# A change to a kernel

A Trainium2 kernel in raw Bass. Each change is traced through the code before it is run; then its result is given, and at the end why.

## The inputs

From the reference program:

~~~python
D_MODEL = 1024
BATCH = 1
SEQ = 512
DEPTH = 2
N_EVEN = (DEPTH + 1) // 2
N_ODD = DEPTH // 2
POOL_WINDOWS = (2, 4, 8, 16)
POOL_GROUPS = 4
POOL_WIDTH = D_MODEL // 2
POOL_GDIM = POOL_WIDTH // POOL_GROUPS
SGU_GROUPS = 4
SGU_WIDTH = D_MODEL // 2
SGU_GDIM = SGU_WIDTH // SGU_GROUPS
SGU_CHUNK = 128
EVEN_IN = POOL_WIDTH + 2 * SGU_WIDTH
EVEN_MIX = POOL_WIDTH + SGU_WIDTH
NSA_HEADS = 8
NSA_KV_GROUPS = 2
NSA_HPG = NSA_HEADS // NSA_KV_GROUPS
NSA_HEAD_DIM = 64
NSA_WIDTH = NSA_HEADS * NSA_HEAD_DIM
NSA_KV_WIDTH = NSA_KV_GROUPS * NSA_HEAD_DIM
CMP_BLOCK = 32
CMP_STRIDE = 16
CMP_HIDDEN = 128
SEL_BLOCK = 64
SEL_TOPK = 16
WINDOW = 512
Q_BLOCK = 128
FORCE_SCORE = 1.0e4
ROPE_THETA = 500000.0
ROPE_DIM = NSA_HEAD_DIM // 4
RET_HEADS = 4
RET_HEAD_DIM = 128
RET_WIDTH = RET_HEADS * RET_HEAD_DIM
RET_CHUNK = 128
RET_THETA = 10000.0
ODD_IN = NSA_WIDTH + 6 * NSA_KV_WIDTH + 3 * NSA_HEADS + 4 * RET_WIDTH
ODD_MIX = NSA_WIDTH + RET_WIDTH
NEG_INF = -1.0e30
SEG = 128
def setup_inputs(seed=0):
    out = dict(first_inputs(seed))
    for name, value in second_inputs(seed + 1).items():
        if name != "x":
            out[name + "_2"] = value
    return out
def setup_inputs(seed=0):
    import zlib
    import numpy as np
    out = dict(_drawn_inputs(seed))
    spreads = {}
    factors = {'ev_sgu_ln_b': 4.5,
     'od_cmp_k_pos': 8.0,
     'attn_norm_2': 3.878,
     'out_norm_dil_2': 5.611,
     'out_norm_fox_2': 5.974,
     'ffn_norm_2': 7.216,
     'b_router_group_2': 8.0,
     'b_router_expert_2': 8.0,
     'final_norm_2': 2.728}
    for name, (base, spread) in spreads.items():
        noise = np.random.default_rng([zlib.crc32(name.encode()), seed]).standard_normal(out[name].shape)
        drawn = base * np.exp(spread * noise) if base else spread * noise
        out[name] = __import__('jax').numpy.asarray(drawn.astype(out[name].dtype))
    for name, factor in factors.items():
        out[name] = (out[name] * factor).astype(out[name].dtype)
    return out
~~~

## The kernel

This version passes the check below. Parts that the changes do not touch are left out, as marked.

~~~python
import numpy as np
from contextlib import ExitStack
import concourse.bass as bass
from concourse import mybir
fp32 = mybir.dt.float32
fp32r = mybir.dt.float32r
bf16 = mybir.dt.bfloat16
i32 = mybir.dt.int32
ALU = mybir.AluOpType
ACT = mybir.ActivationFunctionType
AX = mybir.AxisListType
P = 128
# ... lines 13 to 37 left out
QA_, KA_, VA_, QF_, KF_, VF_, FP_ = 0, 512, 1024, 1536, 2048, 2560, 3072
TW = 640
class Chain:
    def __init__(self, eng, sem, base=0):
        self.eng, self.sem, self.n = eng, sem, base
# ... lines 43 to 47 left out
def program(nc, a, out):
# ... lines 49 to 52 left out
    with ctx:
# ... lines 54 to 72 left out
        ST = nc.alloc_sbuf_tensor_at("ST", [P, 2112], fp32, offset=ST_AT)
# ... lines 74 to 82 left out
        ident = sb("ident", [P, P])
# ... lines 84 to 91 left out
        PB = ctx.enter_context(nc.psum_tensor("PB", [P, 8, 512], fp32))
# ... lines 93 to 112 left out
        def split_chunk(eng, name, n, it=0):
            c, o = chunks[n], (n % 3) * WR
            raw, high = slice(o, o + c["words"]), slice(o + HW, o + HW + c["words"])
            if name == "act":
                eng.wait_ge(ring_full[n % 3], it * 32 + c["value"])
                nc.scalar.activation(RING_R[:, high], RING[:, raw], ACT.Copy).then_inc(s_whi, 1)
# ... lines 119 to 142 left out
        class Sig:
            def __init__(self, name, total):
                if name not in shared:
                    shared[name] = [sem(name), 0]
                self.sem, self.base = shared[name]
                shared[name][1] += total
            def at(self, v):
                return self.sem, v + self.base
        class Norm:
# ... lines 152 to 165 left out
            def squares(self, act, m):
# ... lines 167 to 170 left out
                for i, (c0, c1) in enumerate(self.parts):
# ... lines 172 to 177 left out
            def scale(self, act, m):
                if self.deferred:
                    return
                for i, (c0, c1) in enumerate(self.parts):
                    act.wait_ge(*self.rec.at(m * len(self.parts) + i + 1))
                    nc.scalar.activation(Y[:, m, c0:c1], self.src[:, m, c0:c1], ACT.Copy,
                                         scale=stat[:, 32 + 8 * i + m:33 + 8 * i + m]).then_inc(self.xn.sem, 1)
            def high(self, act, m):
                for u in (2 * m, 2 * m + 1):
                    act.wait_ge(*self.raw.at(u + 1))
                    nc.scalar.activation(self.place(HTH, u), RAW[:, u % 2, :].rearrange("p (a b) -> p a b", a=4),
                                         ACT.Copy).then_inc(self.hi.sem, 1)
# ... lines 190 to 223 left out
            def turn(self, pe, m):
                if self.deferred and self.src_by_tile:
                    pe.wait_ge(self.ready[0][m], 16)
                elif self.normed and not self.deferred:
# ... lines 228 to 230 left out
                for hf in range(2):
# ... lines 232 to 234 left out
                    for k in range(4):
                        t = nc.tensor.transpose(PB[:, u % 4, k * P:(k + 1) * P],
                                                (self.src if self.deferred else Y)[:, m, (4 * hf + k) * P:(4 * hf + k + 1) * P], ident[:])
# ... lines 238 to 240 left out
        class Proj:
            def __init__(self, name, norm, w, width, dst, fn, paired=None, order=None, banks=8):
                self.name, self.norm, self.dst, self.fn, self.paired, self.banks = name, norm, dst, fn, paired, banks
                self.cols = [(c, min(c + 512, width)) for c in range(0, width, 512)]
# ... lines 245 to 249 left out
                for j, (c0, c1) in enumerate(self.cols):
# ... lines 251 to 268 left out
            def pe(self, pe, between=None):
                for j, (c0, c1) in enumerate(self.cols):
# ... lines 271 to 292 left out
            def wait_cols(self, eng, n):
                for e in ("act", "dve"):
                    eng.wait_ge(*self.out[e].at(sum(w[0] == e for w in self.who[:MT * n])))
            def taken(self, eng, name, j, m, dst, src, func):
# ... lines 297 to 301 left out
                elif self.norm.deferred:
# ... lines 303 to 306 left out
            def take(self, eng, name, after=None, before=None):
                for j, (c0, c1) in enumerate(self.cols):
# ... lines 309 to 311 left out
                    for m in range(MT):
                        u = MT * j + m
                        e, func = self.fn(u)
                        if e != name:
                            continue
# ... lines 317 to 324 left out
            def take_steps(self, eng, name, steps):
                last = len(self.cols) - 1
                for j, (c0, c1) in enumerate(self.cols):
# ... lines 328 to 349 left out
        class Down:
# ... lines 351 to 423 left out
            def split_hidden(self, eng, name, j):
                f, o = self.ffn, 2 * (j % 4)
                z = Z[:, 2 * j * 512:(2 * j + 2) * 512].rearrange("p (a t) -> p a t", a=2)
                if name == "act":
                    eng.wait_ge(*f.hid.at(3 + 2 * j + 2))
                    eng.wait_ge(*(f.rows01.at(1) if j == 0 else f.um.at(FT) if j < 4 else self.free.at(j - 3)))
                    nc.scalar.activation(HTH[:, o:o + 2, :], z, ACT.Copy).then_inc(self.xhi.sem, 1)
# ... lines 431 to 693 left out
        def ev_gates(pe):
            pe.wait_ge(s_ev, 16 * 8)
            for g in range(4):
                t = nc.tensor.transpose(PB[:, 0, g * P:(g + 1) * P], sguW[:, g, :], ident[:])
# ... lines 698 to 729 left out
            def at(*calls):
                def go(pe):
                    for f, g in calls:
                        f(pe, g)
                return go
# ... lines 735 to 737 left out
        def ev_last_pe(pe):
            p_ev.wait_all(pe)
            for g in range(4):
                for i in range(MT):
                    t = nc.tensor.transpose(PB[:, 4 + g, i * P:(i + 1) * P], Ze[:, i, 512 + g * P:512 + (g + 1) * P], ident[:])
                t.then_inc(e_um.sem, 1)
        def even_act(act):
# ... lines 745 to 747 left out
            def diff(g):
# ... lines 749 to 751 left out
                nc.scalar.activation(diffT[:, g % 2, :], PB[:, 1 + g % 2, :], ACT.Copy).then_inc(e_ds.sem, 1)
            def pooled(g):
                act.wait_ge(*e_pm.at(g + 1))
                nc.scalar.activation(mixed[:, g, :], PB[:, 3, :], ACT.Copy, scale=pscale[:, g:g + 1]).then_inc(e_ya.sem, 1)
            def at(*calls):
                return lambda: [f(g) for f, g in calls]
# ... lines 758 to 762 left out
            for k in range(4):
                act.wait_ge(*e_ya.at(k + 1))
                nc.scalar.activation(HTH[:, k, :], mixed[:, k, :], ACT.Copy).then_inc(e_hi, 1)
            split_to(act, "act", d_ev.n0 + 2)
            for k in range(4, KT):
                act.wait_ge(*e_yb.at(k - 3))
                nc.scalar.activation(HTH[:, k, :], mixed[:, k, :], ACT.Copy).then_inc(e_hi, 1)
# ... lines 770 to 828 left out
        alt = lambda u: ("dve", None) if u % 2 == 0 else ("act", ACT.Copy)
# ... lines 830 to 932 left out
        def ret_pool_scaled(pool):
            for i, (rope, base) in enumerate(((RET_Q, RQ_), (RET_K, RK_))):
# ... lines 935 to 948 left out
        def ret_turn(pe, h):
# ... lines 950 to 955 left out
            for i, base in enumerate((RQ_, RK_)):
                for m in range(MT):
                    t = nc.tensor.transpose(PB[:, i, m * P:(m + 1) * P], Zo[:, m, base + h * RD:base + (h + 1) * RD], ident[:])
# ... lines 959 to 989 left out
        def ret_qT(h):
            nc.scalar.wait_ge(*t_mm.at(2 * h + 1))
            nc.scalar.activation(rqk_T[h % 2][0], PB[:, 0, :], ACT.Copy).then_inc(t_ev.sem, 1)
# ... lines 993 to 995 left out
        def ret_states(h):
            nc.scalar.wait_ge(*t_s.at(2 * h + 2))
            nc.scalar.activation(Rstate, PB[:, 3, 0:(MT - 1) * RD].rearrange("p (m d) -> p m d", d=RD), ACT.Copy).then_inc(r_st.sem, 1)
# ... lines 999 to 1002 left out
        def ret_taken(h):
            nc.scalar.wait_ge(*t_o.at(h + 1))
            nc.scalar.activation(ret_rows(h), PB[:, 2, :].rearrange("p (m d) -> p m d", m=MT), ACT.Copy).then_inc(r_oe.sem, 1)
# ... lines 1006 to 1048 left out
        PRn = [dead[s][:, 0:1024].rearrange("p (a n) -> p a n", a=2) for s in range(2)]
        PTn = [dead[2 + s][:, 0:1024].rearrange("p (a n) -> p a n", a=2) for s in range(2)]
        def turn_queries(pe, c):
# ... lines 1052 to 1059 left out
            for m in range(MT):
                t = nc.tensor.transpose(PB[:, c, m * P:(m + 1) * P], Zo[:, m, c * P:(c + 1) * P], ident[:])
            t.then_inc(a_qm, 1)
        def queries_act(c):
            nc.scalar.wait_ge(a_qm, c + 1)
            nc.scalar.activation(qTn[:, c, :], PB[:, c, :], ACT.Copy, scale=0.125).then_inc(a_qe, 1)
# ... lines 1066 to 1069 left out
        def turn_keys(pe):
            roped(pe, ROPE_KS)
            pe.wait_ge(c_b, 4)
            for r, base in enumerate((KS_, KW_)):
                for m in range(MT):
                    t = nc.tensor.transpose(PB[:, r, m * P:(m + 1) * P], Zo[:, m, base:base + P], ident[:])
# ... lines 1076 to 1080 left out
        def cmp_turn(pe, i):
# ... lines 1082 to 1087 left out
            for g in range(2):
                for m in range(MT):
                    rows = Zo[:, m, base + g * DH:base + (g + 1) * DH]
                    n = P if m < MT - 1 else P - 1
                    nc.tensor.transpose(PB[0:DH, g, m * P + 1:m * P + 1 + n], rows[0:n, :], ident[0:n, 0:n])
                    t = nc.tensor.matmul(PB[DH:P, g, m * P:(m + 1) * P], rows, ident[:], start=True, stop=True)
# ... lines 1094 to 1140 left out
            def at(*calls):
                def go(pe):
                    for f, x in calls:
                        f(pe, x)
                return go
# ... lines 1146 to 1201 left out
            def head2():
                ret_masked(2)
                ret_kT(3)
                ret_normed(0)
                ret_stats(1)
            def head3():
                rope_dve(dve, ch, 6, (ROPE_Q,), rtmp)
                ret_masked(3)
                ret_normed(1)
                ret_stats(2)
            def head3_out():
                queries_dve(1)
                ret_normed(2)
                ret_stats(3)
            p_od.take_steps(dve, "dve", {(1, 0): lambda: angles_dve(dve, ch), (2, 0): rope_kw_rq, (3, 0): rope_rk,
                                         (4, 0): rope_kc_ks, (4, 1, 1): lambda: cmp_blocks(1), (5, 0): lambda: (keys_dve(), first_head()),
                                         (5, 1, 1): head1, (5, 1, 3): head2, (6, 0): head3, (6, 1, 1): head3_out,
                                         (6, 1, 3): lambda: queries_dve(3)})
            ret_normed(3)
        NSA = [(c, i, r) for c in range(4) for i in range(MT) for r in range(2)]
        NU = len(NSA)
        Y_SEQ = [0, 4, 5, 1, 6, 7, 2, 3]
        RET_AT = {11: 4, 13: 5, 19: 6, 21: 7}
        OUT_AT = {9: 0, 17: 1, 25: 2}
        CMP_AT = {5: 0, 7: 1}
        SPLIT_AT = {14: 1, 22: 2}
        Pc = WK[:, 1024:2048].rearrange("p (a n) -> p a n", a=2)
        PTc = WK[:, 2048:3072].rearrange("p (a n) -> p a n", a=2)
        y_mm = sem("ret_yT_mm")
        y_hi = Sig("attn_y_high", KT)
        y_lo = Sig("attn_y_low", KT)
        a_cs = sem("cmp_attn_mm")
        a_ce = sem("cmp_exp")
        a_cr = sem("cmp_softmax_steps")
        a_cp = sem("cmp_PT")
        a_s = Sig("attn_scores", NU)
        a_mx = Sig("attn_max", 2 * NU)
        SLIDE = T + (MT - 1) * P
        slide = WK[:, 0:SLIDE]
        a_ex = Sig("attn_exp", 2 * NU)
        a_t = Sig("attn_PT_mm", 2 * NU)
        a_pa = Sig("attn_PT_head0", NU)
        a_pb = Sig("attn_PT_head1", NU)
        a_o = Sig("attn_out_mm", 4)
        a_r = Sig("attn_scale", NU)
        a_n0 = Sig("attn_rows_head0", NU // 2)
# ... lines 1248 to 1253 stand in the diff
                w = width(u)
                if u >= 2:
                    pe.wait_ge(*a_ex.at(2 * u - 2))
                for a in range(2):
                    h = slice(a * DH, (a + 1) * DH)
                    t = nc.tensor.matmul(PB[:, 2 * (u % 2) + a, 0:w], qTn[h, c, i * P:(i + 1) * P], kTn[h, r, 0:w],
                                         start=True, stop=True)
                t.then_inc(a_s.sem, 1)
# ... lines 1262 to 1269 stand in the diff
                q = slice(c * NQ, (c + 1) * NQ)
                for a in range(2):
                    t = nc.tensor.matmul(PB[a * DH:(a + 1) * DH, 6 + c % 2, :], vcc[q, a, :], PTc[q, a, :],
                                         start=(c > 0), stop=(c == 0))
                return t
            def values(u):
                c, i, r = NSA[u]
                if u % 8 == 0 and c:
                    if c >= 2:
                        pe.wait_ge(*y_lo.at(3 * (c - 1)))
                    cmp_values(c)
                pe.wait_ge(*a_pa.at(u + 1))
                pe.wait_ge(*a_pb.at(u + 1))
                nb = width(u) // P
                for b in range(nb):
                    for a in range(2):
                        v0 = (VS_, VW_)[r] + a * DH
                        t = nc.tensor.matmul(PB[a * DH:(a + 1) * DH, 6 + c % 2, i * P:(i + 1) * P], Zo[:, b, v0:v0 + DH],
                                             PTn[u % 2][:, a, b * P:(b + 1) * P], start=False,
                                             stop=(c > 0 and u % 8 == 7 and b == nb - 1))
                if u % 8 == 7:
                    if c == 0:
                        t = cmp_values(0)
                    t.then_inc(a_o.sem, 1)
            def turn_cmp(a):
                pe.wait_ge(a_cr, 6 + a)
                for i in range(MT):
                    t = nc.tensor.transpose(PB[:, 7, i * P:(i + 1) * P], Pc[:, a, i * P:(i + 1) * P], ident[:])
                t.then_inc(a_cs, 1)
            def turn_ret(k, bank):
                pe.wait_ge(t_y, MT)
                pe.wait_ge(*y_lo.at(Y_SEQ.index(k)))
                for m in range(MT):
                    t = nc.tensor.transpose(PB[:, bank, m * P:(m + 1) * P], Y[:, m, k * P:(k + 1) * P], ident[:])
                t.then_inc(y_mm, 1)
            pe.wait_ge(a_qe, 2)
            pe.wait_ge(a_qd, 2)
            scores(0)
            scores(1)
            p_od.wait_all(pe)
            for a in range(2):
                nc.tensor.matmul(PB[:, 4 + a, :], ident_b[:], cmask_b[:].unsqueeze(2).to_broadcast([P, MT, 4, NQ]),
                                 start=True, stop=False)
            for i in range(MT):
                for c in range(4):
                    for a in range(2):
                        h = slice(a * DH, (a + 1) * DH)
                        t = nc.tensor.matmul(PB[:, 4 + a, (4 * i + c) * NQ:(4 * i + c + 1) * NQ], qTn[h, c, i * P:(i + 1) * P],
                                             kcT[h, :], start=False, stop=(i == MT - 1 and c == 3))
            t.then_inc(a_cs, 1)
            nc.tensor.matmul(PB[:, 6, :], zero_b[:], causal_b[:].unsqueeze(1).to_broadcast([P, MT, P]), start=True, stop=False)
            pe.wait_ge(a_cr, 2)
# ... lines 1322 to 1328 stand in the diff
                        pe.wait_ge(a_cp, 1)
                    turn_cmp(CMP_AT[u])
# ... lines 1331 to 1336 stand in the diff
        def y_low(dve, k, bank):
            dve.wait_ge(*y_hi.at(Y_SEQ.index(k) + 1))
            nc.vector.tensor_tensor(HTL[:, k, :], PB[:, bank, :], HTH[:, k, :].bitcast(fp32), ALU.subtract).then_inc(y_lo.sem, 1)
        def nsa_act(act):
            def exps(u):
                act.wait_ge(*a_mx.at(2 * u + 2))
                if u >= 2:
                    act.wait_ge(*a_t.at(2 * u - 2))
                for a in range(2):
                    nc.scalar.activation(PRn[u % 2][:, a, 0:width(u)], PB[:, 2 * (u % 2) + a, 0:width(u)], ACT.Exp,
                                         bias=nmax[:, u % 2, a:a + 1], scale=-1.0,
                                         accum_out=nden[:, u // 2 % 4, u % 2, a:a + 1]).then_inc(a_ex.sem, 1)
            exps(0)
            for u in range(NU):
                if u + 1 < NU:
                    exps(u + 1)
                if u == 1:
                    act.wait_ge(a_cr, 2)
                    nc.scalar.activation(WK[:, 1024:2048], WK[:, 1024:2048], ACT.Exp).then_inc(a_ce, 1)
                if u in CMP_AT:
                    act.wait_ge(a_cs, CMP_AT[u] + 2)
                    nc.scalar.activation(PTc[:, CMP_AT[u], :], PB[:, 7, :], ACT.Copy).then_inc(a_cp, 1)
                if u in OUT_AT:
                    act.wait_ge(*a_o.at(OUT_AT[u] + 1))
                    y_high(act, OUT_AT[u], 6 + OUT_AT[u] % 2)
                if u in RET_AT:
                    act.wait_ge(y_mm, RET_AT[u] - 3)
                    y_high(act, RET_AT[u], 6 if u < 16 else 7)
                if u in SPLIT_AT:
# ... lines 1366 to 1372 stand in the diff
            def maxima(u):
                dve.wait_ge(*a_s.at(u + 1))
                w, x = width(u), (MT - 1 - NSA[u][1]) * P
                for a in range(2):
                    s = PB[:, 2 * (u % 2) + a, 0:w]
                    nc.vector.tensor_tensor_reduce(s, s, slide[:, x:x + w], -1.0, 3.0e38, ALU.add, ALU.min, nmax[:, u % 2, a:a + 1]
                                                   ).then_inc(a_mx.sem, 1)
            def normed(u):
                dve.wait_ge(*a_ex.at(2 * u + 2))
                nc.vector.reciprocal(nosc[:, u % 4, 0:2], nden[:, u // 2 % 4, u % 2, :]).then_inc(a_r.sem, 1)
                dve.wait_ge(*a_r.at(u + 1))
                if width(u) > 2 * P:
                    rows_scaled(nc.vector, u, 0).then_inc(a_n0.sem, 1)
            dve.wait_ge(s_ret, 32)
            maxima(0)
            maxima(1)
            dve.wait_ge(a_cs, 1)
            cs = PB[:, 4:6, :].rearrange("p a (j n) -> p a j n", n=NQ)
            nc.vector.tensor_reduce(cmax[:], cs, AX.X, ALU.max, negate=True).then_inc(a_cr, 1)
            dve.wait_ge(a_cr, 1)
            dve.wait_ge(*t_gn.at(RH))
            nc.vector.tensor_tensor(Pc.rearrange("p a (j n) -> p a j n", n=NQ), cs,
                                    cmax[:].unsqueeze(3).to_broadcast([P, 2, 16, NQ]), ALU.add).then_inc(a_cr, 1)
            for u in range(NU):
                normed(u)
                if u + 2 < NU:
                    maxima(u + 2)
                if u == 2:
                    dve.wait_ge(a_ce, 1)
                    nc.vector.tensor_reduce(cden[:], Pc.rearrange("p a (j n) -> p a j n", n=NQ), AX.X, ALU.add).then_inc(a_cr, 1)
                    dve.wait_ge(a_cr, 3)
                    nc.vector.reciprocal(cden[:], cden[:]).then_inc(a_cr, 1)
                    dve.wait_ge(a_cr, 4)
                    dve.wait_ge(o_gate, 2)
                    nc.vector.tensor_tensor(cden[:], cden[:], cgate[:].rearrange("p a i c -> p a (i c)"), ALU.mult).then_inc(a_cr, 1)
                if u - 1 in OUT_AT:
                    y_low(dve, OUT_AT[u - 1], 6 + OUT_AT[u - 1] % 2)
                if u - 1 in RET_AT:
                    y_low(dve, RET_AT[u - 1], 6 if u < 17 else 7)
                if u - 1 in SPLIT_AT:
# ... lines 1413 to 1419 stand in the diff
            if a == 0 and width(u) > 2 * P:
                return a_n0.at(wide)
            return a_n1.at(2 * (u + 1) - wide - (1 if a == 0 else 0))
        def rows_scaled(eng, u, a):
            c, i, r = NSA[u]
            p = PRn[u % 2][:, a, 0:width(u)]
            g = 12 * a + 3 * c + 1 + r
            return eng.tensor_scalar(p, p, nosc[:, u % 4, a:a + 1], gate_s[:, i, g:g + 1], ALU.mult, ALU.mult)
        def nsa_pool(pool):
            for u in range(NU):
                pool.wait_ge(*a_r.at(u + 1))
                if width(u) <= 2 * P:
                    rows_scaled(nc.gpsimd, u, 0).then_inc(a_n1.sem, 1)
                rows_scaled(nc.gpsimd, u, 1).then_inc(a_n1.sem, 1)
                if u in (2, 4):
                    a = u // 2 - 1
                    pool.wait_ge(a_cr, 5)
                    p = Pc[:, a, :].rearrange("p (j n) -> p j n", n=NQ)
                    nc.gpsimd.tensor_tensor(p, p, cden[:, a, :].unsqueeze(2).to_broadcast([P, 16, NQ]), ALU.mult).then_inc(a_cr, 1)
                if 5 <= u < 5 + MT:
                    ret_gate_pool(pool, u - 5)
        def y_ready(eng, k):
            eng.wait_ge(*y_lo.at(Y_SEQ.index(k) + 1))
        d_od = Down("od_out", KT, a["od_w_out"][0], 2, y_ready, order=Y_SEQ, ready_m=lambda eng, m: eng.wait_ge(*y_lo.at(KT)))
        n4 = Norm("n4", X, d_od.ready(), [(0, D)], gain=3)
        f1 = GateUp("ffn1", n4, a["ffn_w_gate"][1], a["ffn_w_up"][1])
        d_f1 = Down("ffn1_down", FT, a["ffn_w_down"][1], 3, ffn=f1)
        n5 = Norm("n5", X, d_f1.ready(), [(0, D)], gain=4, deferred=True)
        Z2 = Z[:, 0:MT * W2].rearrange("p (m n) -> p m n", m=MT)
        Z2 = Z[:, 0:MT * W2].rearrange("p (m n) -> p m n", m=MT)
        turned_in = lambda base: [Z2[:, m, base:base + 512] for m in range(MT)]
        qk_T = [WK[:, 0:2048].rearrange("p (c t) -> p c t", c=4), turned_in(KA_), turned_in(QA_), turned_in(KF_)]
        kdT, qdT, kfT, qfT = [[t[:, c, :] for c in range(4)] if i == 0 else t for i, t in enumerate(qk_T)]
        T_SETS = [(KA_, kdT, 1.0), (QA_, qdT, 0.125), (KF_, kfT, 1.0), (QF_, qfT, 0.125)]
        PR2 = ST[:, 0:2048].rearrange("p (s a n) -> p s a n", s=2, a=2)
        PT2 = turned_in(QF_)
        PT2 = [[PT2[2 * s + a].rearrange("p (k n) -> p k n", k=4) for a in range(2)] for s in range(2)]
        JUNK = WK[:, 2048:3072]
        rb = sb("rb", [NH * 4, NH])
# ... lines 1459 to 1480 left out
        def forget_split_act():
            nc.scalar.wait_ge(s_2, 16 * 3)
            nc.scalar.wait_ge(b_dr, 16)
            nc.scalar.activation(fp_h, fp_raw, ACT.Copy).then_inc(g_w, 1)
# ... lines 1485 to 1497 left out
        def rstd_diagonals(pool):
            for m in range(MT):
                pool.wait_ge(*n5.rec.at(m + 1))
                nc.gpsimd.tensor_scalar(Y[:, 0, m * P:(m + 1) * P], ident[:], stat[:, 32 + m:33 + m], ones[:, 0:1],
# ... lines 1502 to 1505 left out
        def turn_pe(s):
            def go(pe):
# ... lines 1508 to 1513 left out
                for c in range(4):
                    for m in range(MT):
                        t = nc.tensor.transpose(PB[:, c, m * P:(m + 1) * P], Z2[:, m, base + c * P:base + (c + 1) * P], ident[:])
                    t.then_inc(q_mm2, 1)
            return go
        def turn_take(s):
            def go(eng):
                base, dst, scale = T_SETS[s]
                act = eng is nc.scalar
                for c in ((0, 2) if act else (1, 3)):
                    eng.wait_ge(q_mm2, 4 * s + c + 1)
                    if act:
                        nc.scalar.activation(dst[c], PB[:, c, :], ACT.Copy, scale=scale).then_inc(q_te["act"], 1)
# ... lines 1527 to 1540 left out
            ch.add(nc.vector.scalar_tensor_tensor(ltT, lfT, -1.0, lfT, ALU.mult, ALU.min))
            ch.add(nc.vector.tensor_scalar(lfT, lfT, 0.0, None, ALU.min))
            dve.wait_ge(g_ex, 2)
            ch.wait()
            ch.add(nc.vector.tensor_tensor(lfT, leT, lfT, ALU.subtract))
            dve.wait_ge(g_z, 1)
            ch.wait()
            ch.add(nc.vector.tensor_tensor_scan(ltT, lfT, lzT, 0.0, ALU.add, ALU.add))
        g_z = sem("forget_zeros")
        def forget_act():
            act = nc.scalar
            act.wait_ge(g_ch, 4)
            nc.scalar.activation(leT, ltT, ACT.Exp).then_inc(g_ex, 1)
            act.wait_ge(g_ex, 1)
            nc.scalar.activation(leT, leT, ACT.Ln, bias=1.0).then_inc(g_ex, 1)
        ohot = ST[0:NH * 4, 0:TW]
        brow = ST[0:NH, TW:2 * TW]
        badd = ST[0:NH, 2 * TW:3 * TW]
        def bias_pe(pe):
            pe.wait_ge(s_2, 16 * 3)
            pe.wait_ge(s_2b, 16 * 2)
            for k, (c0, c1) in enumerate(((0, 512), (512, TW))):
                t = nc.tensor.matmul(PB[0:NH, 2 + k, 0:c1 - c0], rb[:], ohot[:, c0:c1], start=True, stop=True)
            t.then_inc(b_mm, 1)
        s_2b = sem("bias_consts")
        def bias_dve(dve):
            dve.wait_ge(b_mm, 1)
            for k, (c0, c1) in enumerate(((0, 512), (512, TW))):
                nc.vector.tensor_tensor(brow[:, c0:c1], PB[0:NH, 2 + k, 0:c1 - c0], badd[:, c0:c1], ALU.add).then_inc(b_sb, 1)
        bias_raw = [GP[:].rearrange("p s n -> p (s n)").rearrange("p (h t) -> p h t", h=4), Y[:, :, 512:1024]]
        def load_bias(pool, half):
            src = bass.AP(bias_dram.tensor, half * 4 * TW, [[1, P], [TW, 4], [1, T]])
            pool.dma_start(bias_raw[half], src).then_inc(b_ld, 16)
        TWO = [(f, c, i) for f in range(2) for c in range(4) for i in range(MT)]
        NU2 = len(TWO)
        Y2_AT = {24: 0, 26: 1, 27: 2, 29: 3}
        tmin = sb("two_min", [P, 2, 2])
        tden = sb("two_den", [P, 4, 2])
        t_qk = Sig("attn_scores", NU2)
        t_mx = Sig("attn_max", 2 * NU2)
        t_ex = Sig("attn_exp", 2 * NU2)
        t_tr = Sig("attn_PT_mm", 2 * NU2)
        t_pa = Sig("attn_PT_head0", NU2)
        t_pb = Sig("attn_PT_head1", NU2)
        t_out = Sig("attn_out_mm", 8)
        t_iv = Sig("attn_scale", NU2)
        t_n0 = Sig("attn_rows_head0", NU2 // 2)
        t_n1 = Sig("attn_rows_head1", NU2 + NU2 // 2)
        t_sq = Sig("norm_square", 2 * MT)
        t_st = Sig("norm_stats", 2)
        t_rs = Sig("norm_rstd", 2)
        t_acc = sem("two_squares_added")
        t_ss = sem("two_squares_mm")
        t_sc = sem("two_squares_taken")
        t_half = sem("two_dil_out_mm")
        t_hx = sem("two_dil_out_added")
        t_yh = Sig("attn_y_high", KT)
        t_yl = Sig("attn_y_low", KT)
        ACC = [JUNK[:, 0:512], WK[:, 0:512]]
        SQ = JUNK[:, 512:1024]
        SUMS_AT = 22
        def width2(u):
            return (TWO[u][2] + 1) * P
        def normed2_at(u, a):
            wide = sum(width2(v) > 2 * P for v in range(u + 1))
            if a == 0 and width2(u) > 2 * P:
                return t_n0.at(wide)
            return t_n1.at(2 * (u + 1) - wide - (1 if a == 0 else 0))
        def rows2_scaled(eng, u, a):
            p = PR2[:, u % 2, a, 0:width2(u)]
            return eng.tensor_scalar(p, p, tden[:, u % 4, a:a + 1], ones[:, 0:1], ALU.mult, ALU.mult)
        def sums_pe(pe, f, o):
            pe.wait_ge(t_acc, 3 * (f + 1))
            for m in range(MT):
                t = nc.tensor.matmul(o[:, m:m + 1], ACC[f][:, m * P:(m + 1) * P], ones[:, 0:1], start=True, stop=True)
            t.then_inc(t_ss, 1)
        def sums_dve(dve, f, o):
            dve.wait_ge(t_ss, f + 1)
            nc.vector.tensor_copy(stat[:, 8 + 4 * f:12 + 4 * f], o).then_inc(t_sc, 1)
        DIL_SUMS, FOX_SUMS = PB[:, 0, 508:512], PB[:, 6, 0:4]
        def two_pe(pe):
            def scores(u):
                f, c, i = TWO[u]
                w = width2(u)
                q, k = ((qdT, kdT), (qfT, kfT))[f]
                if u >= 2:
                    pe.wait_ge(*t_ex.at(2 * u - 2))
                if u == SUMS_AT + 2:
                    sums_pe(pe, 0, DIL_SUMS)
                for a in range(2):
                    h = slice(a * DH, (a + 1) * DH)
                    t = nc.tensor.matmul(PB[:, 2 * (u % 2) + a, 0:w], q[c][h, i * P:(i + 1) * P], k[c][h, 0:w],
                                         start=True, stop=(f == 0))
                if f == 1:
                    for a in range(2):
                        t = nc.tensor.matmul(PB[:, 2 * (u % 2) + a, i * P:w], ident_b[:], causal_b[:], start=False, stop=True)
                t.then_inc(t_qk.sem, 1)
# ... lines 1638 to 1645 stand in the diff
                n = 4 * f + c
                if i == 0 and n >= 2:
                    pe.wait_ge(*t_yl.at(n - 1))
                    pe.wait_ge(*t_sq.at(n - 1))
                pe.wait_ge(*t_pa.at(u + 1))
                pe.wait_ge(*t_pb.at(u + 1))
                v0 = (VA_, VF_)[f] + c * P
                nb = width2(u) // P
                for b in range(nb):
                    for a in range(2):
                        t = nc.tensor.matmul(PB[a * DH:(a + 1) * DH, 6 + n % 2, i * P:(i + 1) * P],
                                             Z2[:, b, v0 + a * DH:v0 + (a + 1) * DH], PT2[u % 2][a][:, b, :],
                                             start=(b == 0), stop=(b == nb - 1))
                if i == MT - 1:
                    t.then_inc(t_out.sem, 1)
            p_2.wait_all(pe)
            turned_wait(pe, 4)
            scores(0)
            scores(1)
# ... lines 1665 to 1673 stand in the diff
            nc.scalar.activation(HTH[:, k, :], PB[:, 6 + k % 2, :], ACT.Copy, scale=gains[:, 5, k:k + 1]).then_inc(t_yh.sem, 1)
        def y2_low(dve, k):
            dve.wait_ge(*t_yh.at(k + 1))
            dve.wait_ge(*t_sq.at(k + 1))
            nc.vector.scalar_tensor_tensor(HTL[:, k, :], PB[:, 6 + k % 2, :], gains[:, 5, k:k + 1], HTH[:, k, :].bitcast(fp32),
                                           ALU.mult, ALU.subtract).then_inc(t_yl.sem, 1)
        def square2(act, k):
            f, c = k // 4, k % 4
            if k:
                act.wait_ge(t_acc, 3 * f + max(c - 1, 0))
            nc.scalar.activation(SQ if c else ACC[f], PB[:, 6 + k % 2, :], ACT.Square).then_inc(t_sq.sem, 1)
        def root2(act, half):
            act.wait_ge(t_sc, half + 1)
            nc.scalar.activation(stat[:, 24 + 4 * half:28 + 4 * half], stat[:, 8 + 4 * half:12 + 4 * half], ACT.Sqrt,
                                 bias=stat[:, 60:61], scale=1.0 / 512).then_inc(t_st.sem, 1)
        def rstd2(dve, half):
            dve.wait_ge(*t_st.at(half + 1))
            nc.vector.reciprocal(stat[:, 40 + 4 * half:44 + 4 * half], stat[:, 24 + 4 * half:28 + 4 * half]).then_inc(t_rs.sem, 1)
        def two_act(act):
            def exps(u):
                act.wait_ge(*t_mx.at(2 * u + 2))
                if u >= 2:
                    act.wait_ge(*t_tr.at(2 * u - 2))
                w = width2(u)
                for a in range(2):
                    nc.scalar.activation(PR2[:, u % 2, a, 0:w], PB[:, 2 * (u % 2) + a, 0:w], ACT.Exp,
                                         bias=tmin[:, u % 2, a:a + 1], scale=-1.0,
                                         accum_out=tden[:, u % 4, a:a + 1]).then_inc(t_ex.sem, 1)
            exps(0)
            for u in range(NU2):
                if u + 1 < NU2:
                    exps(u + 1)
                if u >= 5 and u % 4 == 1:
                    y2_high(act, u // 4 - 1)
                    square2(act, u // 4 - 1)
                if u == SUMS_AT + 1:
# ... lines 1710 to 1716 stand in the diff
            root2(act, 0)
            root2(act, 1)
        def two_dve(dve):
            def maxima(u):
                f, c, i = TWO[u]
                w = width2(u)
                dve.wait_ge(*t_qk.at(u + 1))
                if u == SUMS_AT + 2:
                    sums_dve(dve, 0, DIL_SUMS)
                for a in range(2):
                    h = 2 * c + a
                    table = CK[h][:, 0:w] if f else bias_raw[h // 4][:, h % 4, w - 1::-1]
                    s = PB[:, 2 * (u % 2) + a, 0:w]
                    nc.vector.tensor_tensor_reduce(s, s, table, -1.0, 3.0e38, ALU.add, ALU.min, tmin[:, u % 2, a:a + 1]
                                                   ).then_inc(t_mx.sem, 1)
            def normed(u):
                dve.wait_ge(*t_ex.at(2 * u + 2))
                nc.vector.reciprocal(tden[:, u % 4, :], tden[:, u % 4, :]).then_inc(t_iv.sem, 1)
                if width2(u) > 2 * P:
                    dve.wait_ge(*t_iv.at(u + 1))
                    rows2_scaled(nc.vector, u, 0).then_inc(t_n0.sem, 1)
            dve.wait_ge(b_ld, 32)
            maxima(0)
            maxima(1)
            for u in range(NU2):
                normed(u)
                if u + 2 in (16, 24):
                    dve.wait_ge(g_ck, 16 * (u // 8))
                if u + 2 < NU2:
                    maxima(u + 2)
                if u >= 6 and u % 4 == 2:
                    y2_low(dve, u // 4 - 1)
                if u == SUMS_AT + 2:
# ... lines 1750 to 1756 stand in the diff
            rstd2(dve, 1)
        def two_pool(pool):
            def added(k):
                f, c = k // 4, k % 4
                if c:
                    pool.wait_ge(*t_sq.at(k + 1))
                    if c >= 2:
                        pool.wait_ge(t_acc, 3 * f + c - 1)
                    nc.gpsimd.tensor_tensor(ACC[f], ACC[f], SQ, ALU.add).then_inc(t_acc, 1)
            for u in range(NU2):
                pool.wait_ge(*t_iv.at(u + 1))
                if width2(u) <= 2 * P:
                    rows2_scaled(nc.gpsimd, u, 0).then_inc(t_n1.sem, 1)
                rows2_scaled(nc.gpsimd, u, 1).then_inc(t_n1.sem, 1)
                if u >= 6 and u % 4 == 2:
                    added(u // 4 - 1)
            added(KT - 1)
        def load_sums(sp, half):
            if half == 0:
                sp.wait_ge(g_dr, 16)
            else:
                sp.wait_ge(g_ck, 16)
                sp.wait_ge(*t_mx.at(NU2))
            src = bass.AP(c_dram.tensor, half * 4 * T, [[0, P], [T, 4], [1, T]])
            sp.dma_start(Y[:, :, half * 512:(half + 1) * 512], src).then_inc(g_ck, 16)
        d_2 = Down("out2", KT, a["w_out_2"][0], None, lambda eng, k: eng.wait_ge(*t_yl.at(k + 1)))
        chunks[d_2.n0 + 1]["done"] = t_half, MT
        n6 = Norm("n6", X, d_2.ready(), [(0, D)], rows=GP[:, 0, :], split=False)
        def out2_pe(pe):
            def tile(j, m, start, stop):
                wh, wl = [x.rearrange("p (k n) -> p k n", n=D) for x in parts(d_2.n0 + j)]
                for kk in range(2):
                    k, c = 2 * j + kk, slice(m * P, (m + 1) * P)
                    for hf in range(2):
                        w = slice(hf * 512, (hf + 1) * 512)
                        t = product(PB[:, 2 * m + hf, :], (HTH[:, k, c], HTL[:, k, c]), (wh[:, kk, w], wl[:, kk, w]),
                                    start=(start and kk == 0), stop=(stop and kk == 1))
                return t
# ... lines 1795 to 2040 left out
        step_of = {p: s for s, p in enumerate(pair_of)}
# ... lines 2042 to 2140 left out
        def moe_pe(pe):
            def turn_rows(s):
# ... lines 2143 to 2145 left out
                for hf in range(2):
                    for k in range(4):
                        t = nc.tensor.transpose(PB[:, hf, k * P:(k + 1) * P],
                                                Xg[:, s % 2, (4 * hf + k) * P:(4 * hf + k + 1) * P], ident[:])
# ... lines 2150 to 2160 left out
            def turn_hidden(s):
                pe.wait_ge(m_h, s + 1)
                for j in range(2):
                    t = nc.tensor.transpose(PB[:, 4 + s % 2, j * P:(j + 1) * P], Hh[:, s % 2, j * P:(j + 1) * P], ident[:])
                t.then_inc(m_ht, 1)
            def down(s):
# ... lines 2167 to 2169 left out
                else:
                    pe.wait_ge(m_wd[s % 2], 32 * sum(x % 3 != 2 for x in range(s % 2, s + 1, 2)))
# ... lines 2172 to 2242 left out
        def last_pool(pool):
# ... lines 2244 to 2246 left out
            for m in range(MT):
                for k, r in enumerate((R1, R2)):
# ... lines 2249 to 2284 left out
        def _(sp):
            sp.wait_ge(s_init, 1)
            sp.dma_start(ident[:], a["c_ident"]).then_inc(s_const, 16)
# ... lines 2288 to 2468 left out
def shape_constants():
# ... lines 2470 to 2473 left out
    for g, w in enumerate((2, 4, 8, 16)):
# ... lines 2475 to 2523 left out
~~~

## The check

Each version is built for the chip and then run in the instruction-level simulator with its race detector on. The run must end, and the outputs must be finite and agree with the reference within bounds. A version can fail by a data race, a semaphore race, a deadlock, NaN or inf, wrong values, a read of memory that it has not written, or a refusal by the build. The simulator fills memory that was never written with NaN and refuses most reads of bytes that still belong to an earlier tile.

## Change 1, to the kernel above

~~~diff
--- before.py
+++ after.py
@@ -1248,6 +1248,10 @@
         a_n1 = Sig("attn_rows_head1", NU + NU // 2)
         def width(u):
             return (NSA[u][1] + 1) * P
+        def narrow(w):
+            return w <= 2 * P
+        def turned_in_bank(u, w, a):
+            return PB[:, 4 + u % 2, 2 * P * a:2 * P * a + w] if narrow(w) else PB[:, 4 + a, 0:w]
         def nsa_pe(pe):
             def scores(u):
                 c, i, r = NSA[u]
@@ -1262,8 +1266,9 @@
             def turned(u):
                 for a in range(2):
                     pe.wait_ge(*normed_at(u, a))
+                    o = turned_in_bank(u, width(u), a)
                     for b in range(width(u) // P):
-                        t = nc.tensor.transpose(PB[:, 4 + a, b * P:(b + 1) * P], PRn[u % 2][:, a, b * P:(b + 1) * P], ident[:])
+                        t = nc.tensor.transpose(o[:, b * P:(b + 1) * P], PRn[u % 2][:, a, b * P:(b + 1) * P], ident[:])
                     t.then_inc(a_t.sem, 1)
             def cmp_values(c):
                 pe.wait_ge(a_cp, 2)
@@ -1322,7 +1327,8 @@
             for u in range(NU):
                 if u + 2 < NU:
                     scores(u + 2)
-                if u >= 1:
+                both_narrow = u >= 1 and narrow(width(u)) and narrow(width(u - 1))
+                if u >= 1 and not both_narrow:
                     values(u - 1)
                 if u in CMP_AT:
                     if u == 7:
@@ -1331,6 +1337,8 @@
                 if u in RET_AT:
                     turn_ret(RET_AT[u], 6 if u < 16 else 7)
                 turned(u)
+                if both_narrow:
+                    values(u - 1)
             values(NU - 1)
         def y_high(act, k, bank):
             nc.scalar.activation(HTH[:, k, :], PB[:, bank, :], ACT.Copy).then_inc(y_hi.sem, 1)
@@ -1366,7 +1374,7 @@
                     split_to(act, "act", d_od.n0 + SPLIT_AT[u])
                 act.wait_ge(*a_t.at(2 * u + 1))
                 w = width(u)
-                nc.scalar.activation(PTn[u % 2][:, 0, 0:w], PB[:, 4, 0:w], ACT.Copy).then_inc(a_pa.sem, 1)
+                nc.scalar.activation(PTn[u % 2][:, 0, 0:w], turned_in_bank(u, w, 0), ACT.Copy).then_inc(a_pa.sem, 1)
             act.wait_ge(*a_o.at(4))
             y_high(act, 3, 7)
         def nsa_dve(dve):
@@ -1413,7 +1421,7 @@
                     split_to(dve, "dve", d_od.n0 + SPLIT_AT[u - 1])
                 dve.wait_ge(*a_t.at(2 * u + 2))
                 w = width(u)
-                nc.vector.tensor_copy(PTn[u % 2][:, 1, 0:w], PB[:, 5, 0:w]).then_inc(a_pb.sem, 1)
+                nc.vector.tensor_copy(PTn[u % 2][:, 1, 0:w], turned_in_bank(u, w, 1)).then_inc(a_pb.sem, 1)
             y_low(dve, 3, 7)
         def normed_at(u, a):
             wide = sum(width(v) > 2 * P for v in range(u + 1))
@@ -1638,8 +1646,9 @@
             def turned(u):
                 for a in range(2):
                     pe.wait_ge(*normed2_at(u, a))
+                    o = turned_in_bank(u, width2(u), a)
                     for b in range(width2(u) // P):
-                        t = nc.tensor.transpose(PB[:, 4 + a, b * P:(b + 1) * P], PR2[:, u % 2, a, b * P:(b + 1) * P], ident[:])
+                        t = nc.tensor.transpose(o[:, b * P:(b + 1) * P], PR2[:, u % 2, a, b * P:(b + 1) * P], ident[:])
                     t.then_inc(t_tr.sem, 1)
             def values(u):
                 f, c, i = TWO[u]
@@ -1665,9 +1674,12 @@
             for u in range(NU2):
                 if u + 2 < NU2:
                     scores(u + 2)
-                if u >= 1:
+                both_narrow = u >= 1 and narrow(width2(u)) and narrow(width2(u - 1))
+                if u >= 1 and not both_narrow:
                     values(u - 1)
                 turned(u)
+                if both_narrow:
+                    values(u - 1)
             values(NU2 - 1)
         def y2_high(act, k):
             act.wait_ge(*t_out.at(k + 1))
@@ -1710,7 +1722,7 @@
                     split_to(act, "act", d_2.n0 + 3)
                 act.wait_ge(*t_tr.at(2 * u + 1))
                 w = width2(u)
-                nc.scalar.activation(PT2[u % 2][0][:, 0:w // P, :].rearrange("p k n -> p (k n)"), PB[:, 4, 0:w], ACT.Copy
+                nc.scalar.activation(PT2[u % 2][0][:, 0:w // P, :].rearrange("p k n -> p (k n)"), turned_in_bank(u, w, 0), ACT.Copy
                                      ).then_inc(t_pa.sem, 1)
             y2_high(act, KT - 1)
             square2(act, KT - 1)
@@ -1750,7 +1762,7 @@
                     split_to(dve, "dve", d_2.n0 + 3)
                 dve.wait_ge(*t_tr.at(2 * u + 2))
                 w = width2(u)
-                nc.vector.tensor_copy(PT2[u % 2][1][:, 0:w // P, :].rearrange("p k n -> p (k n)"), PB[:, 5, 0:w]).then_inc(t_pb.sem, 1)
+                nc.vector.tensor_copy(PT2[u % 2][1][:, 0:w // P, :].rearrange("p k n -> p (k n)"), turned_in_bank(u, w, 1)).then_inc(t_pb.sem, 1)
             y2_low(dve, KT - 1)
             rstd2(dve, 0)
             sums_dve(dve, 1, FOX_SUMS)
~~~

### Trace

1. The hunks, in order.
- Hunk 1 adds `narrow(w)` (w ≤ 256) and `turned_in_bank`: narrow steps use bank `4 + u % 2`, columns `256*a : 256*a + w`; wide steps keep bank `4 + a`, columns `0:w`.
- Hunk 2: NSA `turned(u)` transposes into `turned_in_bank`; `a_t` is still incremented once per head.
- Hunks 3 and 4: in the NSA loop on TensorE, `values(u - 1)` moves after `turned(u)` when steps u and u−1 are both narrow; its waits on `a_pa`, `a_pb`, `y_lo`, `a_cp` move with it.
- Hunk 5: the ScalarE copy into `PTn[u % 2][:, 0]` reads `turned_in_bank(u, w, 0)`.
- Hunk 6: the VectorE copy into `PTn[u % 2][:, 1]` reads `turned_in_bank(u, w, 1)`.
- Hunks 7 to 10: the same four edits in the second attention (`t_tr`, `t_pa`, `t_pb`, `PT2`).

2. Shapes and widths. `PB` is `[P, 8, 512]` fp32, so one index is one 2 KiB bank. SEQ = 512 and `PB[:, c, m * P:(m + 1) * P]` over `range(MT)` give MT = 4. In NSA, u = 8c + 2i + r, so widths run 128, 128, 256, 256, 384, 384, 512, 512: u % 8 in 0..3 is narrow, and `both_narrow` holds for u % 8 in 1, 2, 3. In TWO, i = u % 4, widths 128, 256, 384, 512: `both_narrow` holds for u % 4 = 1. The largest narrow slice is `256:512`, inside the bank. Operands remain fp32 PSUM read by ScalarE and VectorE, both legal; no space grows.

3. Is each read written first? u = 0: head 0 writes `PB[:, 4, 0:128]`, head 1 writes `PB[:, 4, 256:384]`; ScalarE reads the first slice, VectorE the second. u = 3: bank 5, columns 0:256 and 256:512, on both sides. u = 31: wide, banks 4 and 5, 0:512. Writer and reader call one function with the same arguments, so the data lands where it is read.

4. The accesses inside one narrow step. TensorE, `turned(0)`:
- a = 0: wait `normed_at(0, 0)` = `a_n1.at(1)`, transpose into bank 4, `a_t` reaches 1.
- a = 1: wait `normed_at(0, 1)` = `a_n1.at(2)`, transpose into bank 4, `a_t` reaches 2.

ScalarE waits `a_t.at(2 * u + 1)` = 1, then reads `PB[:, 4, 0:128]` on all 128 partitions. VectorE waits `a_t.at(2 * u + 2)` = 2, then reads `PB[:, 4, 256:384]`.

Question: what keeps the ScalarE read apart from the head-1 transpose? The transpose waits only on `a_n1`, which GpSimd increments after `rows_scaled`; it does not wait on `a_pa`. ScalarE's wait is met by the head-0 increment alone. Its earlier instructions in trip 0 are `exps(0)` and `exps(1)`, which wait on `a_mx` 2 and 4; those follow `scores(0)` and `scores(1)`, issued before `turned(0)`. No chain links the two accesses. In the passing code they were in banks 4 and 5; they now share bank 4 and all four quadrants.

The Trainium skill, "PSUM — Partial Sum Buffer", states that two different engines on one bank and quadrant at once raise a collision error even at disjoint columns, and that guards must go by bank, not by address. A TensorE write and a ScalarE read of bank 4 are unordered at u = 0.

5. Second pair in the same step: ScalarE's read of bank 4 and VectorE's read of bank 4. VectorE waits on `a_t` 2, never on `a_pa`; ScalarE never waits on `a_pb`. The same page counts a ScalarE read against a VectorE read as a collision. This pair is unordered too, and both pairs recur at every u % 8 in 0..3: bank 4 for u = 0, 2, bank 5 for u = 1, 3, up to u = 27.

6. Across steps: is bank `4 + u % 2` free when `turned(u)` starts without `values(u - 1)` ahead of it?
- u = 1: bank 5, last read by VectorE's `cs` operations; `pe.wait_ge(a_cr, 2)` stands before the loop and closes it. Step 0 uses bank 4 only.
- u = 2: bank 4, read in step 0; `values(0)` ran at the end of trip 1 and waited `a_pa.at(1)`, `a_pb.at(1)`.
- u = 3: bank 5, covered by `values(1)` at the end of trip 2.
- u = 4: wide, both banks; `values(2)` ended trip 3 and `values(3)` precedes `turned(4)`.
- u = 8: `values(7)` precedes it. u = 9: bank 5, last read in step 7, already covered.

The cross-step reuse holds.

7. `PTn[u % 2]` overwrite. The copy of step u must follow `values(u - 2)`, which reads that buffer. For u = 2, `values(0)` is issued after `turned(1)` and before `turned(2)`. The Trainium skill, "TensorE: Matmul & The Clock Gate", states that matmuls start and complete in program order, so `a_t` 5 implies `values(0)` has finished. For u = 3, `values(1)` precedes `turned(3)` likewise. Ordered.

8. Neighbours of the moved call. At u = 9, `values(8)` with `cmp_values(1)` (bank 7, wait `a_cp` 2) now follows `turned(9)`; ScalarE reaches `a_cp` 2 in its trip 7. At u = 11, `turn_ret(4, 6)` now precedes `values(10)`: bank 6 against bank 7, distinct. At u = 17, `values(16)` waits `y_lo.at(3)`. `Y_SEQ` begins 0, 4, 5, and VectorE issues `y_low` for 5 in trip 14, so it is reachable. At u = 19, `turn_ret(6, 7)` precedes `values(18)`, c = 2, bank 6; its own wait `y_lo.at(4)` is unchanged and is met in VectorE's trip 18, which needs only `a_o` 2 from `values(15)` and `turned(17)`. At u = 25, `values(24)` waits `y_lo.at(6)`, issued in trip 22. Every semaphore total is unchanged and no cycle appears.

9. Second attention. u = 0: bank 4, `t_tr` waits 1 and 2, the same two unordered pairs as steps 4 and 5; u = 1: bank 5. At u = 9, `values(8)` moves behind `turned(9)` with its waits `t_yl.at(1)` and `t_sq.at(1)`, produced in trips 6 and 5. Bank reuse at u = 5 is covered by `values(3)` in trip 4. Sums in banks 0 and 6 are untouched.

10. Accumulation bits: only transposes write banks 4 and 5 inside these loops, and the value groups in banks 6 and 7 keep their relative order. The numbers are not altered by the reordering.

11. Weighing. Addresses, counts and cross-step ordering all close; no deadlock, stale read or build refusal follows from the printed lines. What remains is certain on every schedule as a missing order: in `turned(0)` of NSA, the head-1 transpose into bank 4 against ScalarE's copy out of bank 4, then ScalarE's read against VectorE's. How finely the detector tracks PSUM the Trainium skill does not say; the check lists a bank conflict as a data race. The forecast is a data race on PSUM bank 4 at NSA step 0.

Verdict before the run: it fails with a data race (chance of passing: 8 in 100).

### Result

The version failed with a data race.

~~~text
PsumBankConflict: PSUM bank conflict (core 0): Activation READ(PB) and the earlier PE WRITE(PB) both use PSUM bank 4, partitions 0-31, and nothing orders them: the earlier instruction is PE instruction #3239 and engine Activation is only synchronized with PE instructions through #3238.
Prior Instruction I-7347 :  PE Matmult wait:S[attn_rows_head1]>=2 out=[dt.float32@PB_set+2304:[[4096, 128], [1, 128]]] in=[dt.float32@ident_set:[[128, 128], [1, 128]], dt.float32@Z_set+1816:[[13408, 128], [1, 128]]] start_tensor_calc=True stop_tensor_calc=True is_transpose=True tile_size=(128, 128) tile_position=(0, 0)  update:S[attn_PT_mm]++1
Current Instruction I-1607 : ACT Activation wait:S[attn_PT_mm]>=1 out=[dt.float32@Z_set+8008:[[13408, 128], [1, 128]]] in=[dt.float32@PB_set+2048:[[4096, 128], [1, 128]], 0, 1, 0] func=ActivationFunctionType.Copy  update:S[attn_PT_head0]++1
~~~

## Trying a fix

Steps 4 and 5 found it. ScalarE's copy reads `PB_set+2048` after `attn_PT_mm` 1 (PE #3238); PE #3239, released by `attn_rows_head1` 2, writes `PB_set+2304` in the same bank 4. ScalarE must await both transposes, VectorE then ScalarE's copy; step 9's `t_tr` waits need both too.

~~~diff
--- before.py
+++ after.py
@@ -1373,5 +1373,5 @@
                 if u in SPLIT_AT:
                     split_to(act, "act", d_od.n0 + SPLIT_AT[u])
-                act.wait_ge(*a_t.at(2 * u + 1))
+                act.wait_ge(*a_t.at(2 * u + (2 if narrow(width(u)) else 1)))
                 w = width(u)
                 nc.scalar.activation(PTn[u % 2][:, 0, 0:w], turned_in_bank(u, w, 0), ACT.Copy).then_inc(a_pa.sem, 1)
@@ -1421,4 +1421,6 @@
                     split_to(dve, "dve", d_od.n0 + SPLIT_AT[u - 1])
                 dve.wait_ge(*a_t.at(2 * u + 2))
+                if narrow(width(u)):
+                    dve.wait_ge(*a_pa.at(u + 1))
                 w = width(u)
                 nc.vector.tensor_copy(PTn[u % 2][:, 1, 0:w], turned_in_bank(u, w, 1)).then_inc(a_pb.sem, 1)
@@ -1721,5 +1723,5 @@
                 if u == SUMS_AT + 1:
                     split_to(act, "act", d_2.n0 + 3)
-                act.wait_ge(*t_tr.at(2 * u + 1))
+                act.wait_ge(*t_tr.at(2 * u + (2 if narrow(width2(u)) else 1)))
                 w = width2(u)
                 nc.scalar.activation(PT2[u % 2][0][:, 0:w // P, :].rearrange("p k n -> p (k n)"), turned_in_bank(u, w, 0), ACT.Copy
@@ -1762,4 +1764,6 @@
                     split_to(dve, "dve", d_2.n0 + 3)
                 dve.wait_ge(*t_tr.at(2 * u + 2))
+                if narrow(width2(u)):
+                    dve.wait_ge(*t_pa.at(u + 1))
                 w = width2(u)
                 nc.vector.tensor_copy(PT2[u % 2][1][:, 0:w // P, :].rearrange("p k n -> p (k n)"), turned_in_bank(u, w, 1)).then_inc(t_pb.sem, 1)
~~~

In each narrow step the shared bank now sees both transposes, then ScalarE's read, then VectorE's; `values` still guards its reuse. No increment or total changes. The new risk is a cycle through VectorE's wait on `a_pa` or `t_pa`, but ScalarE's trip u needs only `maxima(u + 1)` and `normed(u)`, which VectorE issues before that wait. A second fault in left-out lines remains possible, though unlikely. Chance of passing: 90 in 100.

The patched version passed the check.

The pass confirms the added order; the read-against-read part was never a message of its own, and the patched version was not run on a chip. The patch cures the fault in both attentions. Narrow steps give up ScalarE's copy beside the head-1 transpose, and the two copies side by side. "VectorE then ScalarE's copy" is one order; the reverse serves too. "needs only `maxima(u + 1)` and `normed(u)`" omits `a_o`, `y_mm` and, at u = 1, `a_cr`, and in the second attention `t_out` and `t_acc`; none of them needs VectorE's copy of step u.

## Why change 1 failed

Guards on PSUM go by bank and quadrant: two engines there need an order even at disjoint columns, reads included (the Trainium skill, "PSUM — Partial Sum Buffer"). Before the change, `PB[:, 4 + a, ...]` gave each head its own bank, so ScalarE's wait for head 0 alone was enough. A chip can be harmed too: for accesses that overlap in time, that page reports status 1004 and wrong reads (this kernel on a chip: not run).

The trace in hindsight. Steps 4 and 5 decided it; step 4 names the pair that the run reported. Step 4 is wrong only in placing `exps(0)` in trip 0: ScalarE issues it before the loop, and the missing order is the same.

Step 8 is false in "needs only `a_o` 2 from `values(15)` and `turned(17)`". In trip 18 VectorE first runs `normed(18)` and `maxima(20)`; the latter waits `a_s.at(21)` from `scores(20)`. TensorE issues that in its trip 18, so no cycle forms.

Step 8 also passed over the left-out waits of `split_to`, and step 2 inferred MT = 4 from shapes, since its definition is left out.

Step 11 is wrong that the check lists a bank conflict as a data race: the printed check names no bank conflict, and only the result shows it classed that way. The message settles step 11's doubt about the detector: it reports bank and partitions for accesses to disjoint columns. The failing run stopped before step 5's read-against-read pair could show; the patched version orders that pair by `a_pa` and `t_pa`.

To carry over. When a change packs two TensorE outputs into one PSUM bank and quadrant, check that every read there by another engine is ordered against every write there, not only against the write of its own columns. Check also that ScalarE and VectorE do not read the same bank and quadrant without an order between them.
